# Hymba layer step: two attention groups, cached decode, gated FFN, per-layer embedding

A Trainium2 kernel in Tile, and a series of changes to it. Each change is traced through the code, then its result is given.

The kernel normalises and transposes nine 128-token tiles, projects them to queries, keys and values in two groups, and stores high and low float32r parts in DRAM tiles. Prompt attention runs as a software pipeline in `run`: `scores` for one unit, `flip` (transposes) `lag` units later, `outputs` two units after that, and `finish` once per head pair. The generator `decode` handles the eight cached sequences, and `advance` interleaves it with the projection and attention generators. TensorE multiplies and transposes into PSUM, ScalarE and VectorE empty it and split results into two parts, and GpSimd does SBUF-only work. Tile pools give every tag a fixed number of slots, and dependencies tracked per tile order writers, readers and slot reuse; output projection, gated FFN, embedding gate and final norm follow.

## The kernel

This version passes the check below.

~~~python
from contextlib import ExitStack
from itertools import zip_longest
import numpy as np
import concourse.bacc as _bacc
import concourse.bass as bass
import concourse.tile as tile
from concourse import mybir
from concourse._compat import with_exitstack
from concourse.bass_utils import run_bass_kernel_spmd as _run
from concourse.masks import make_identity
F32 = mybir.dt.float32
F32R = mybir.dt.float32r
BF16 = mybir.dt.bfloat16
AF = mybir.ActivationFunctionType
ALU = mybir.AluOpType
AX = mybir.AxisListType
PSUM = bass.MemoryType.PSUM
DRAM = bass.MemoryType.DRAM
P = 128
D = 1024
KT = 8
NP = 8
NT = 9
HD = 64
DFF = 2816
EPS = 1e-6
NEG = -1e30
LATE = 3
OB, TB = 1, 1
def interleave(main, side, ratio):
    due = 0.0
    for _ in main:
        due += ratio
        while due >= 1.0:
            due -= 1.0
            if next(side, "end") == "end":
                due = float("-inf")
    for _ in side:
        pass
@with_exitstack
def tile_hymba_step(
    ctx: ExitStack,
    tc: tile.TileContext,
    x_prompt: bass.AP,
    x_sample: bass.AP,
    p_prompt: bass.AP,
    p_sample: bass.AP,
    cache_sb_k: bass.AP,
    cache_sb_v: bass.AP,
    cache_cb_k: bass.AP,
    cache_cb_v: bass.AP,
    g_mix: bass.AP,
    w_in: bass.AP,
    rel: bass.AP,
    rel_new: bass.AP,
    g_out_sb: bass.AP,
    g_out_cb: bass.AP,
    w_out: bass.AP,
    g_ffn: bass.AP,
    w_gate: bass.AP,
    w_up: bass.AP,
    w_down: bass.AP,
    g_ple: bass.AP,
    w_ple_gate: bass.AP,
    w_ple_proj: bass.AP,
    g_final: bass.AP,
    consts: bass.AP,
    y_prompt: bass.AP,
    y_sample: bass.AP,
    sb_k_p: bass.AP,
    sb_v_p: bass.AP,
    cb_k_p: bass.AP,
    cb_v_p: bass.AP,
    sb_k_s: bass.AP,
    sb_v_s: bass.AP,
    cb_k_s: bass.AP,
    cb_v_s: bass.AP,
):
    nc = tc.nc
    V, A, G, T = nc.vector, nc.scalar, nc.gpsimd, nc.tensor
    cst = ctx.enter_context(tc.tile_pool(name="cst", bufs=1))
    dram = ctx.enter_context(tc.tile_pool(name="dram", bufs=1, space=DRAM))
    ident = cst.tile([P, P], F32, name="ident")
    make_identity(nc, ident)
    identb = cst.tile([P, P], BF16, name="identb")
    V.tensor_copy(identb, ident)
    maskb = cst.tile([P, P], BF16, name="maskb")
    G.memset(maskb, 0.0)
    G.affine_select(out=maskb, in_=maskb, pattern=[[-1, P]], compare_op=ALU.is_ge, fill=NEG, base=-1,
                    channel_multiplier=1)
    nhalf = cst.tile([P, 16], F32, name="nhalf")
    V.memset(nhalf, -0.5)
    g_out = cst.tile([P, KT], F32, name="g_out")
    zero = cst.tile([P, P], F32, name="zero")
    V.memset(zero, 0.0)
    x_tok = [x_prompt[0, t * P : (t + 1) * P, :] for t in range(NP)] + [x_sample.rearrange("b i d -> (b i) d")]
    p_tok = [p_prompt[0, 0, t * P : (t + 1) * P, :] for t in range(NP)] + [
        p_sample[0].rearrange("b i d -> (b i) d")
    ]
    y_tok = [y_prompt[0, t * P : (t + 1) * P, :] for t in range(NP)] + [y_sample.rearrange("b i d -> (b i) d")]
    def mm3(out, ah, al, bh, bl, start, stop):
        T.matmul(out, lhsT=ah, rhs=bh, start=start, stop=False)
        T.matmul(out, lhsT=ah, rhs=bl, start=False, stop=False)
        T.matmul(out, lhsT=al, rhs=bh, start=False, stop=stop)
    def sub(eng, out, a, hi):
        eng.tensor_tensor(out, a, hi.bitcast(F32), op=ALU.subtract)
    def rstd_of(pool, ss, n, scale, tag):
        r = pool.tile([P, n], F32, name="r_" + tag, tag="r_" + tag)
        V.tensor_scalar(r[:, :n], ss, scale, EPS, op0=ALU.mult, op1=ALU.add)
        G.tensor_tensor(r[:, :n], r[:, :n], nhalf[:, :n], op=ALU.pow)
        return r
    def load_row(pool, src, tag):
        t_ = pool.tile([P, D], F32, name="row_" + tag, tag=tag)
        nc.sync.dma_start(t_, src.broadcast_to([P, D]))
        return t_
    class Chunks:
        def __init__(self, pool, pre, width, raws, pairs):
            self.pool, self.pre, self.width, self.raws, self.pairs = pool, pre, width, raws, pairs
        def raw(self, src, k, n):
            r = self.pool.tile([P, self.width], F32, name=self.pre + "raw", tag=self.pre + "raw", bufs=self.raws)
            v = r[:, : k * n].rearrange("p (k n) -> p k n", k=k)
            nc.sync.dma_start(v, src)
            return v
        def pair(self, k, n):
            out = []
            for part in ("hi", "lo"):
                t_ = self.pool.tile([P, self.width], F32R, name=self.pre + part, tag=self.pre + part, bufs=self.pairs)
                out.append(t_[:, : k * n].rearrange("p (k n) -> p k n", k=k))
            return out
        def parts(self, v, k, n, cuts, eng=None):
            h, l = self.pair(k, n)
            s = k // cuts
            for i in range(cuts):
                o = slice(i * s, (i + 1) * s)
                A.copy(h[:, o], v[:, o])
                sub(eng or G, l[:, o], v[:, o], h[:, o])
            return h, l
        def load(self, src, k, n, cuts=2):
            return self.parts(self.raw(src, k, n), k, n, cuts)
    def cols(w, c, n=256):
        return w[:, c * n : (c + 1) * n].rearrange("(k p) c -> p k c", p=P)
    class Transposed:
        def __init__(self):
            self.t = [[[None, None] for g in range(3)] for n in "hl"]
        def add(self, pool, half, name):
            for n in range(2):
                for g in range(3):
                    self.t[n][g][half] = pool.tile([P, KT // 2, 384], F32R, name=f"{name}{'hl'[n]}{g}{half}")
        def rows(self, g, k):
            return [self.t[n][g][k // 4][:, k % 4] for n in range(2)]
        def tok(self, t, k):
            g, o = divmod(t, 3)
            return [v[:, o * P : (o + 1) * P] for v in self.rows(g, k)]
        def dst(self, t, half):
            g, o = divmod(t, 3)
            return [self.t[n][g][half][:, :, o * P : (o + 1) * P] for n in range(2)]
    def transposed(pst, h, hT, t):
        for half in range(2):
            dh, dl = hT.dst(t, half)
            pt = pst.tile([P, 512], F32, name="pt", tag="T")
            for j in range(4):
                c = (half * 4 + j) * P
                T.transpose(pt[:, j * P : (j + 1) * P], h[:, c : c + P], ident)
            pv = pt.rearrange("p (k n) -> p k n", k=4)
            A.copy(dh, pv)
            sub(V, dl, pv, dh)
    def normed(pool, x, g_row, t, bufs=2):
        h = pool.tile([P, D], F32, name="hrow", tag="hrow", bufs=bufs)
        ss = pool.tile([P, 1], F32, name="ss", tag="ss")
        A.activation(h, x, AF.Square, accum_out=ss)
        r = rstd_of(pool, ss, 1, 1.0 / D, "n")
        V.scalar_tensor_tensor(h, x, r[:, 0:1], g_row, op0=ALU.mult, op1=ALU.mult)
        return h
    qkT = [[[dram.tile([4, P, NT * P], F32, name=f"{nm}T{g}{n}") for n in "hl"] for nm in "qk"] for g in range(2)]
    vhl = [dram.tile([2, NT * P, 512], F32, name=f"v{g}") for g in range(2)]
    mixp = [dram.tile([NP * P, P], F32, name=f"mixp{i}") for i in range(8)]
    proj = dram.tile([NT * P, D], F32, name="proj")
    mixs = [dram.tile([8 * P, HD], F32, name=f"mixs{i}") for i in range(2)]
    kv_prompt = {(0, 1): sb_k_p, (0, 2): sb_v_p, (1, 1): cb_k_p, (1, 2): cb_v_p}
    kv_sample = {(0, 1): sb_k_s, (0, 2): sb_v_s, (1, 1): cb_k_s, (1, 2): cb_v_s}
    def qkv_group(grp, ch, hT, stg, pso, pst):
        def parts(n, src, scale=1.0):
            hl = [stg.tile([P, 384], F32R, name=f"st{x}", tag=f"st{x}")[:, :n] for x in "hl"]
            if scale == 1.0:
                A.copy(hl[0], src)
                sub(V, hl[1], src, hl[0])
            else:
                A.activation(hl[0], src, AF.Copy, scale=scale)
                V.scalar_tensor_tensor(hl[1], src, scale, hl[0].bitcast(F32), op0=ALU.mult, op1=ALU.subtract)
            return [x.bitcast(F32) for x in hl]
        def transposed_out(w, c, g, hl):
            for x in range(2):
                nc.sync.dma_start(qkT[grp][w][x][c, :, g * 384 : (g + 1) * 384], hl[x])
        order = [(w, c) for w in (1, 2, 0) for c in range(2)]
        for i, (w, c) in enumerate(order):
                if i == 0:
                    nxt = ch.load(cols(w_in[0], (grp * 3 + w) * 2 + c), KT, 256, 4)
                wh, wl = nxt
                if i + 1 < len(order):
                    w2, c2 = order[i + 1]
                    nxt = ch.load(cols(w_in[0], (grp * 3 + w2) * 2 + c2), KT, 256, 2)
                if w == 0:
                    for pr in range(2):
                        m = slice(pr * P, (pr + 1) * P)
                        for g in range(3):
                            ps = pso.tile([P, 384], F32, name="ps", tag="O")
                            for k in range(KT):
                                mm3(ps, wh[:, k, m], wl[:, k, m], *hT.rows(g, k), k == 0, k == KT - 1)
                            transposed_out(0, c * 2 + pr, g, parts(384, ps, HD**-0.5))
                            yield
                    continue
                for g in range(3):
                    st = stg.tile([P, 3, 256], F32, name="st", tag="st", bufs=2)
                    for o in range(3):
                        ps = pso.tile([P, 256], F32, name="ps", tag="O")
                        for k in range(KT):
                            mm3(ps, *hT.tok(g * 3 + o, k), wh[:, k], wl[:, k], k == 0, k == KT - 1)
                        (V.tensor_copy if o % 2 else A.copy)(st[:, o], ps)
                        if o < 2:
                            yield
                    if w == 1:
                        for pr in range(2):
                            pt = pst.tile([P, 384], F32, name="pt", tag="T")
                            for o in range(3):
                                T.transpose(pt[:, o * P : (o + 1) * P], st[:, o, pr * P : (pr + 1) * P], ident)
                            transposed_out(1, c * 2 + pr, g, parts(384, pt))
                    else:
                        sv = stg.tile([P, 12, 2, HD], F32R, name="sv", tag="sv", bufs=1)
                        flat = st.rearrange("p t (h d) -> p (t h) d", d=HD)
                        A.copy(sv[:, :, 0, :], flat)
                        sub(G, sv[:, :, 1, :], flat, sv[:, :, 0, :])
                        nc.sync.dma_start(
                            vhl[grp][c, g * 384 : (g + 1) * 384, :].rearrange("(t p) n -> p t n", p=P),
                            sv.bitcast(F32).rearrange("p (t h) x d -> p t (h x d)", t=3),
                        )
                    first = 4 if grp else 0
                    ts_ = [t for t in range(g * 3, g * 3 + 3) if first <= t < NP]
                    if ts_:
                        lo, hi = ts_[0], ts_[-1] + 1
                        nc.sync.dma_start(
                            kv_prompt[grp, w][0, 0, (lo - first) * P : (hi - first) * P, c * 4 : c * 4 + 4, :]
                            .rearrange("(t p) h d -> p t (h d)", p=P),
                            st[:, lo - g * 3 : hi - g * 3],
                        )
                    if g == 2:
                        nc.sync.dma_start(
                            kv_sample[grp, w][0, :, :, c * 4 : c * 4 + 4, :].rearrange("b i h d -> (b i) (h d)"),
                            st[:, 2],
                        )
                    yield
    def decode(ch, dk):
        sel = dk.tile([P, 2, P], F32, name="sel")
        nc.sync.dma_start(sel, consts[:, 0:256].rearrange("p (a b) -> p a b", a=2))
        causal = dk.tile([P, 16], F32, name="causal")
        nc.sync.dma_start(causal, consts[:, 256:272])
        bias = dk.tile([P, 528], F32, name="bias")
        nc.sync.dma_start(bias, rel_new)
        new = {}
        def sample(grp, what):
            if what == "v":
                t_ = dk.tile([P, 2, 4, 2, HD], F32R, name="sv")
                nc.sync.dma_start(t_.bitcast(F32).rearrange("p c h x d -> p c (h x d)"),
                                  vhl[grp][:, NP * P :, :].rearrange("c p n -> p c n"))
                new[grp, what] = [t_[:, :, :, x, :] for x in range(2)]
                return
            for x in range(2):
                t_ = dk.tile([P, 4, P], F32R, name=f"s{what}{x}", tag=f"s{what}{x}")
                nc.sync.dma_start(t_.bitcast(F32), qkT[grp]["qk".index(what)][x][:, :, NP * P :].rearrange("c p n -> p c n"))
                new.setdefault((grp, what), []).append(t_)
        for what in "qkv":
            sample(0, what)
        qbd = []
        for i in range(2):
            pair = [dk.tile([P, 4, P], F32R, name=f"qbd{i}{j}") for j in range(2)]
            for t_ in pair:
                G.tensor_copy(t_, zero.unsqueeze(1).broadcast_to([P, 4, P]))
            qbd.append(pair)
        yield
        nkc = [4, 2]
        batch = [{"grp": grp, "b": b} for grp in range(2) for b in range(8)]
        seq = []
        for n in range(17):
            ks = [("k", n, c) for c in range(nkc[batch[n]["grp"]])] if n < 16 else []
            vs = [("v", n - 1, c) for c in range(nkc[batch[n - 1]["grp"]])] if n else []
            for pieces in zip_longest(ks, vs):
                seq += [x for x in pieces if x]
        raws, split = {}, {}
        def fetch(i):
            kind, n, c = seq[i]
            grp, b = batch[n]["grp"], batch[n]["b"]
            src = ((cache_sb_k, cache_cb_k) if kind == "k" else (cache_sb_v, cache_cb_v))[grp]
            src = src[0, b, c * 256 : (c + 1) * 256]
            raws[i] = ch.raw(src.rearrange("(n p) h d -> p n (h d)", p=P), 2, 512)
        def prepare(i):
            kind, n, c = seq[i]
            st, raw = batch[n], raws.pop(i)
            grp, b = st["grp"], st["b"]
            last = c == nkc[grp] - 1
            if kind == "v":
                h, l = ch.parts(raw, 2, 512, 1)
                first = [st["wn"]] if c == 0 else []
                split[i] = h, l, flip(first + [st["w"][:, n * P : (n + 1) * P] for n in (2 * c, 2 * c + 1)])
                return
            if c == 0:
                qT = new[grp, "q"]
                q = st["q"] = qbd[n % 2]
                for part in range(2):
                    for half in range(2):
                        s = slice(half * 64, half * 64 + 64)
                        flat = q[part].rearrange("p a b -> p (a b)")[s]
                        dst = bass.AP(
                            tensor=flat.tensor,
                            offset=flat[:, half * 16 : half * 16 + 1].offset,
                            ap=[flat.ap[0], [160, 4], [1, 16]],
                        )
                        G.tensor_copy(dst, qT[part][s, :, b * 16 : b * 16 + 16].bitcast(F32))
                st["w"] = dk.tile([P, nkc[grp] * 256 + 16], F32, name="wdec", tag="w", bufs=2)
                st["mx"] = None
            nk = 272 if last else 256
            kh, kl = ch.pair(4, nk)
            for m in range(2):
                pt = ps["d"].tile([P, 512], F32, name="pt", tag="T")
                for pr in range(4):
                    T.transpose(pt[:, pr * P : (pr + 1) * P], raw[:, m, pr * P : (pr + 1) * P], ident)
                pv = pt.rearrange("p (k n) -> p k n", k=4)
                A.copy(kh[:, :, m * P : (m + 1) * P], pv)
                sub(V, kl[:, :, m * P : (m + 1) * P], pv, kh[:, :, m * P : (m + 1) * P])
            if last:
                kT = new[grp, "k"]
                G.tensor_copy(kh[:, :, 256:272], kT[0][:, :, b * 16 : b * 16 + 16].bitcast(F32))
                G.tensor_copy(kl[:, :, 256:272], kT[1][:, :, b * 16 : b * 16 + 16].bitcast(F32))
                if n == 7:
                    sample(1, "q")
                    sample(1, "k")
            split[i] = kh, kl, None
        def flip(srcs):
            pt = ps["d"].tile([P, 512], F32, name="pt", tag="T")
            for i, src in enumerate(srcs):
                T.transpose(pt[:, i * P : (i + 1) * P], src, ident)
            wt = dk.tile([P, 3, 2, P], F32R, name="wt", tag="wt", bufs=2)[:, : len(srcs)]
            wv = wt.rearrange("p n q (h x i) -> p (n q h) x i", h=4, x=2)
            pv = pt[:, : len(srcs) * P].rearrange("p (m i) -> p m i", i=16)
            A.copy(wv[:, :, 0, :], pv)
            sub(V, wv[:, :, 1, :], pv, wv[:, :, 0, :])
            return wt
        def scores(st, c, kh, kl):
            grp = st["grp"]
            nk = 272 if c == nkc[grp] - 1 else 256
            q, w = st["q"], st["w"][:, c * 256 : c * 256 + nk]
            sc = ps["s"].tile([P, 512], F32, name="sdec", tag="S")[:, :nk]
            for pr in range(4):
                mm3(sc, q[0][:, pr], q[1][:, pr], kh[:, pr], kl[:, pr], pr == 0, pr == 3)
            if grp == 0:
                A.activation(w, sc, AF.Sigmoid)
            else:
                mx = dk.tile([P, 1], F32, name="mx", tag="mx", bufs=4)
                V.tensor_tensor_reduce(w, sc, bias[:, c * 256 : c * 256 + nk], 1.0,
                                       -3e38 if st["mx"] is None else st["mx"], ALU.add, ALU.max, accum_out=mx)
                st["mx"] = mx
        def weights(st):
            n_old = nkc[st["grp"]] * 256
            n_all = n_old + 16
            if st["grp"] == 0:
                w = st["w"]
                G.tensor_tensor(w[:, n_old:], w[:, n_old:], causal, op=ALU.mult)
                keep = dk.tile([P, n_all], F32, name="keep", tag="keep", bufs=1)
                G.tensor_scalar(keep, w, -1.0, 1.0, op0=ALU.mult, op1=ALU.add)
                rev = keep[:, ::-1]
                V.tensor_tensor_scan(rev, rev, zero[:, 0:1].to_broadcast([P, n_all]), 1.0, op0=ALU.mult, op1=ALU.add)
                V.tensor_tensor(w[:, : n_all - 1], w[:, : n_all - 1], keep[:, 1:], op=ALU.mult)
                st["rs"] = None
            else:
                w, mx = st["w"], st["mx"]
                sm = dk.tile([P, 1], F32, name="sm", tag="sm", bufs=2)
                rs = dk.tile([P, 1], F32, name="rs", tag="rs", bufs=2)
                V.tensor_scalar(mx, mx, -1.0, None, op0=ALU.mult)
                A.activation(w, w, AF.Exp, bias=mx, accum_out=sm)
                V.reciprocal(rs, sm)
                st["rs"] = rs
            wn = dk.tile([P, P], F32, name="wn", tag="wn", bufs=2)
            G.tensor_copy(wn, zero[:, :P])
            b = st["b"]
            G.tensor_copy(wn[:, b * 16 : b * 16 + 16], st["w"][:, n_old:])
            st["wn"] = wn
        def outputs(st, c, vh, vl, wt):
            if c == 0:
                st["acc"] = ps["a"].tile([P, 2, 256], F32, name="acc", tag="A")
            acc, last = st["acc"], nkc[st["grp"]] - 1
            def add(wt_, vh_, vl_, first, last):
                for q in range(2):
                    s = wt_[:, q]
                    T.matmul(acc[:, q], lhsT=s, rhs=vh_[:, q], start=(first and q == 0), stop=False)
                    T.matmul(acc[:, q], lhsT=s, rhs=vl_[:, q], start=False, stop=(last and q == 1))
            if c == 0:
                add(wt[:, 0], *new[st["grp"], "v"], True, False)
                if st["grp"] == 0 and st["b"] == 7:
                    sample(1, "v")
            for n in range(2):
                add(wt[:, n + (c == 0)], *[v[:, n].rearrange("p (q c) -> p q c", q=2) for v in (vh, vl)], False, c == last and n == 1)
        def finish(st):
            b, acc = st["b"], st["acc"]
            own = dk.tile([P, 2, 64], F32, name="own", tag="own", bufs=2)
            av = acc.rearrange("p q (h d) -> p q h d", h=4)
            for h in range(4):
                s = slice(h * 32, h * 32 + 32)
                (V.tensor_copy if h % 2 else A.copy)(own[s], av[s, :, h, :])
            po = ps["d"].tile([P, 64], F32, name="po", tag="T")
            for q in range(2):
                T.matmul(po, lhsT=sel[:, q], rhs=own[:, q], start=(q == 0), stop=(q == 1))
            ss = dk.tile([P, 1], F32, name="ssd", tag="ssd", bufs=2)
            on = dk.tile([P, 64], F32, name="on", tag="on", bufs=2)
            ow = dk.tile([P, 64], F32, name="ow", tag="ow", bufs=2)
            if st["rs"] is not None:
                V.tensor_scalar(on, po, st["rs"], None, op0=ALU.mult)
            else:
                V.tensor_copy(on, po)
            A.activation(ow, on, AF.Square, accum_out=ss)
            r = rstd_of(dk, ss, 1, 1.0 / HD, "d")
            V.tensor_scalar(ow, on, r[:, 0:1], None, op0=ALU.mult)
            nc.sync.dma_start(mixs[st["grp"]][b * P : (b + 1) * P, :], ow)
        fetch(0)
        fetch(1)
        prepare(0)
        for i, (kind, n, c) in enumerate(seq):
            if i + 2 < len(seq):
                fetch(i + 2)
            late = i + 1 < len(seq) and seq[i + 1][2] == 0 and kind == "k"
            if i + 1 < len(seq) and not late:
                prepare(i + 1)
            h, l, wt = split.pop(i)
            if kind == "k":
                scores(batch[n], c, h, l)
                if c == nkc[batch[n]["grp"]] - 1:
                    weights(batch[n])
            else:
                outputs(batch[n], c, h, l, wt)
                if c == nkc[batch[n]["grp"]] - 1:
                    finish(batch[n])
            if late:
                prepare(i + 1)
            yield
    def attention(ap_, ps, lag):
        def prepare(p8):
            grp, pr = divmod(p8, 4)
            st = {"pr": pr, "grp": grp}
            if grp:
                st["rs"] = ap_.tile([P, NP, 2], F32, name="rsum", tag="rsum", bufs=2)
            return st
        def head(st, hh):
            grp, pr = st["grp"], st["pr"]
            hs = slice(hh * 64, hh * 64 + 64)
            (qh, ql), (kh, kl) = [[qkT[grp][w][x][pr] for x in range(2)] for w in range(2)]
            hd = {}
            for nm, parts in (("qq", (ql, qh) if hh else (qh, ql)), ("kkh", (kh, kh))):
                t_ = ap_.tile([P, D], F32R, name=nm, tag=nm, bufs=2)
                for i in range(2):
                    nc.sync.dma_start(t_[i * 64 : i * 64 + 64].bitcast(F32), parts[i][hs, :D])
                hd[nm] = t_
            if hh == 0:
                st["kl"] = ap_.tile([P, D], F32R, name="kl", tag="kl", bufs=2)
                nc.sync.dma_start(st["kl"].bitcast(F32), kl[:, :D])
            hd["kl"], hd["qh"] = st["kl"][hs], hd["qq"][hs]
            vv = ap_.tile([P, NP, 2, HD], F32R, name="vv", tag="vv", bufs=2)
            hc = ((pr % 2) * 2 + hh) * P
            nc.sync.dma_start(
                vv.bitcast(F32).rearrange("p t x d -> p t (x d)"),
                vhl[grp][pr // 2, : NP * P, hc : hc + P].rearrange("(t p) n -> p t n", p=P),
            )
            hd["v"] = vv
            if st["grp"]:
                toep = ap_.tile([P, D], F32, name="toep", tag="keepa", bufs=3)[:, :640]
                nc.sync.dma_start(toep, rel[st["pr"] * 2 + hh])
                G.memset(toep[0:64, 576:640], NEG)
                G.memset(toep[64:128, 0:64], NEG)
                hd["toep"] = toep
            st[hh] = hd
        def scores(st, hh, t):
            grp, hd = st["grp"], st[hh]
            kb0 = max(0, t - 4) if grp else 0
            n = (t + 1 - kb0) * P
            w = ap_.tile([P, D], F32, name="w", tag="wa", bufs=lag + 1)[:, :n]
            cut = {5: 384, 6: 512, 7: 512, 8: 512}.get(n // P, n)
            qs = slice(t * P, (t + 1) * P)
            mx = None
            for lo, hi in ((0, cut), (cut, n)):
                if lo == hi:
                    break
                sc = ps["s"].tile([P, 512], F32, name="S", tag="S")[:, : hi - lo]
                kc = slice(kb0 * P + lo, kb0 * P + hi)
                diag = not grp and hi == n
                T.matmul(sc, lhsT=hd["qq"][:, qs], rhs=hd["kkh"][:, kc], start=True, stop=False)
                T.matmul(sc, lhsT=hd["qh"][:, qs], rhs=hd["kl"][:, kc], start=False, stop=not diag)
                if diag:
                    T.matmul(sc[:, hi - lo - P :], lhsT=identb, rhs=maskb, start=False, stop=True)
                if not grp:
                    A.activation(w[:, lo:hi], sc, AF.Sigmoid)
                else:
                    m = ap_.tile([P, 1], F32, name="mxp", tag="mxp", bufs=6)
                    V.tensor_tensor_reduce(w[:, lo:hi], sc, hd["toep"][:, 640 - n + lo : 640 - n + hi], 1.0,
                                           -3e38 if mx is None else mx, ALU.add, ALU.max, accum_out=m)
                    mx = m
            if not grp:
                keep = ap_.tile([P, D], F32, name="keep", tag="keepa", bufs=3)[:, :n]
                V.tensor_scalar(keep, w, -1.0, 1.0, op0=ALU.mult, op1=ALU.add)
                rev = keep[:, ::-1]
                V.tensor_tensor_scan(rev, rev, zero[:, 0:1].to_broadcast([P, n]), 1.0, op0=ALU.mult, op1=ALU.add)
                G.tensor_tensor(w[:, : n - 1], w[:, : n - 1], keep[:, 1:], op=ALU.mult)
            else:
                V.tensor_scalar(mx, mx, -1.0, None, op0=ALU.mult)
                A.activation(w, w, AF.Exp, bias=mx, accum_out=st["rs"][:, t, hh : hh + 1])
            return w
        def flip(st, hh, t, w):
            grp = st["grp"]
            g = t // 2
            kb0 = max(0, t - 4) if grp else 0
            base = max(0, 2 * g - 4) if grp else 0
            if t % 2 == 0:
                st["wt"] = [ap_.tile([P, 8, 256], F32R, name=f"wt{n}", tag=f"wta{n}", bufs=2) for n in "hl"]
            wth, wtl = st["wt"]
            nb = t + 1 - kb0
            for c0 in range(0, nb, 4):
                c1 = min(c0 + 4, nb)
                pt = ps["t"].tile([P, 512], F32, name="pt", tag="T")
                for c in range(c0, c1):
                    T.transpose(pt[:, (c - c0) * P : (c - c0 + 1) * P], w[:, c * P : (c + 1) * P], ident)
                pv = pt[:, : (c1 - c0) * P].rearrange("p (k n) -> p k n", n=P)
                ks = slice(kb0 + c0 - base, kb0 + c1 - base)
                qs = slice((t % 2) * P, (t % 2) * P + P)
                A.copy(wth[:, ks, qs], pv)
                sub(V, wtl[:, ks, qs], pv, wth[:, ks, qs])
            return st["wt"]
        def outputs(st, hh, g, wt):
            wth, wtl = wt
            grp = st["grp"]
            og, gq = divmod(g, 2)
            base = max(0, 2 * g - 4) if grp else 0
            nkb = 2 * g + 2 - base
            if gq == 0:
                st["po"] = ps["o"].tile([P, 512], F32, name="po", tag="O")
            po = st["po"]
            order = [2 * g] + [kb for kb in range(base, 2 * g + 2) if kb != 2 * g]
            for i, kb in enumerate(order):
                c0, c1 = 0, 256
                if kb == 2 * g + 1:
                    c0 = P
                if grp and kb == 2 * g - 4:
                    c1 = P
                vs = st[hh]["v"][:, kb].rearrange("p a d -> p (a d)")
                dst = po[:, gq * 256 + c0 : gq * 256 + c1]
                T.matmul(dst, lhsT=vs, rhs=wth[:, kb - base, c0:c1], start=(i == 0), stop=False)
                T.matmul(dst, lhsT=vs, rhs=wtl[:, kb - base, c0:c1], start=False, stop=(i == nkb - 1))
            if gq == 1:
                if hh == 0 and og == 0:
                    st["ob"] = ap_.tile([P, D], F32, name="ob", tag="ob", bufs=OB)
                own, other = slice(hh * 64, hh * 64 + 64), slice(64 - hh * 64, 128 - hh * 64)
                tmp = ap_.tile([P, 512], F32, name="obt", tag="obt", bufs=TB)
                A.copy(tmp[own], po[other])
                V.tensor_tensor(st["ob"][own, og * 512 : og * 512 + 512], po[own], tmp[own], op=ALU.add)
        def finish(st):
            pr, grp, ob = st["pr"], st["grp"], st["ob"]
            osb = ap_.tile([P, NP, P], F32, name="osb", tag="osb", bufs=1)
            on = ap_.tile([P, NP, P], F32, name="on", tag="on", bufs=1)
            for og in range(2):
                pt = ps["t"].tile([P, 512], F32, name="pt", tag="T")
                for j in range(4):
                    o = (og * 4 + j) * P
                    T.transpose(pt[:, j * P : (j + 1) * P], ob[:, o : o + P], ident)
                h = slice(og * 4, og * 4 + 4)
                A.copy(osb[:, h], pt.rearrange("p (t c) -> p t c", t=4))
                A.activation(on[:, h], osb[:, h], AF.Square)
            ss = ap_.tile([P, 2 * NP], F32, name="sso", tag="sso", bufs=2)
            V.tensor_reduce(ss, on.rearrange("p t (h d) -> p (t h) d", h=2), axis=AX.X, op=ALU.add)
            if grp:
                rs = st["rs"].rearrange("p t h -> p (t h)")
                V.reciprocal(rs, rs)
                V.tensor_tensor(ss, ss, rs, op=ALU.mult)
                V.tensor_tensor(ss, ss, rs, op=ALU.mult)
                r = rstd_of(ap_, ss, 2 * NP, 1.0 / HD, "o")
                G.tensor_tensor(r, r, rs, op=ALU.mult)
            else:
                r = rstd_of(ap_, ss, 2 * NP, 1.0 / HD, "o")
            for og in range(2):
                h, r8 = slice(og * 4, og * 4 + 4), r[:, og * 8 : og * 8 + 8]
                G.tensor_tensor(on[:, h].rearrange("p t (h d) -> p (t h) d", h=2),
                                osb[:, h].rearrange("p t (h d) -> p (t h) d", h=2),
                                r8.unsqueeze(2).broadcast_to([P, 8, HD]), op=ALU.mult)
            nc.sync.dma_start(mixp[grp * 4 + pr][:, :].rearrange("(t p) c -> p t c", p=P), on)
        def run(p8s):
            units = [(pr, hh, t) for pr in p8s for hh in range(2) for t in range(NP)]
            ws, wts = {}, {}
            for i in range(len(units) + lag + 3 + 2):
                if i < len(units):
                    pr, hh, t = units[i]
                    if t == 3:
                        if hh == 0:
                            head(st[pr], 1)
                        elif pr < 7:
                            st[pr + 1] = prepare(pr + 1)
                            head(st[pr + 1], 0)
                    ws[i] = scores(st[pr], hh, t)
                j = i - lag
                if 0 <= j < len(units):
                    pr, hh, t = units[j]
                    wts[j] = flip(st[pr], hh, t, ws.pop(j))
                k = j - 2
                if 0 <= k < len(units):
                    pr, hh, t = units[k]
                    wt = wts.pop(k)
                    if t % 2:
                        outputs(st[pr], hh, t // 2, wt)
                m = k - 1
                if 0 <= m < len(units) and units[m][1:] == (1, NP - 1):
                    finish(st[units[m][0]])
                yield
        st = {0: prepare(0)}
        head(st[0], 0)
        return run
    left, right = ExitStack(), ExitStack()
    ps = {}
    def pool(stack, name, side, bufs=1):
        return stack.enter_context(tc.tile_pool(name=name, bufs=bufs, side=side, reuse_waits="tile"))
    def banks(stack, side, **n):
        for k, m in n.items():
            ps[k] = stack.enter_context(
                tc.tile_pool(name=f"ps_{k}_{len(pool_names)}", bufs=m, space=PSUM, side=side, reuse_waits="tile")
            )
            pool_names.append(k)
    pool_names = []
    def advance(main, side, ratio, steps=None):
        due, n = 0.0, 0
        while steps is None or n < steps:
            if next(main, "end") == "end":
                break
            n += 1
            due += ratio
            while due >= 1.0:
                due -= 1.0
                next(side, None)
        return n
    banks(right, "right", d=2, a=1)
    banks(left, "left", t=2, o=2, s=1)
    ch = Chunks(pool(left, "w1", "left"), "w", 2048, 1, 2)
    hp = pool(left, "h1", "left")
    stg = pool(left, "stg", "left", 2)
    hT = Transposed()
    hT.add(hp, 0, "hT")
    hT.add(hp, 1, "hT")
    with tc.tile_pool(name="x1", bufs=2, side="right") as xp:
        for t in range(NT):
            x = xp.tile([P, D], F32, name="x", tag="x", bufs=4)
            nc.sync.dma_start(x, x_tok[t])
            if t == 0:
                g_row = load_row(xp, g_mix[0:1, :], "grow")
            transposed(ps["t"], normed(xp, x, g_row, t, 3), hT, t)
    for _ in qkv_group(0, ch, hT, stg, ps["o"], ps["t"]):
        pass
    for i, g in enumerate((g_out_sb, g_out_cb)):
        nc.sync.dma_start(g_out[:, i * 4 : i * 4 + 4], g.rearrange("o (k p) -> p (o k)", p=P))
    dstack = ExitStack()
    dp = pool(dstack, "dA", "right")
    dec = decode(Chunks(dp, "d", 1088, 2, 2), dp)
    advance(qkv_group(1, ch, hT, stg, ps["o"], ps["t"]), dec, 0.9)
    left.close()
    banks(left, "left", s=2, t=2, o=1)
    at = pool(left, "at", "left")
    att = attention(at, ps, 3)(range(8))
    pstack = ExitStack()
    pp = pool(pstack, "pp", "left", 2)
    def embed():
        wc = Chunks(pp, "p", 1024, 1, 2)
        wj = [wc.load(w_ple_proj[0][:, c * 512 : c * 512 + 512].rearrange("(k p) c -> p k c", p=P), 2, 512)
              for c in range(2)]
        for t in range(NT):
            pn = pp.tile([P, 256], F32, name="pn", tag="pn")
            nc.sync.dma_start(pn, p_tok[t])
            pt = ps["t"].tile([P, 512], F32, name="pt", tag="T")
            for j in range(2):
                T.transpose(pt[:, j * P : (j + 1) * P], pn[:, j * P : (j + 1) * P], ident)
            pT = [pp.tile([P, 2, P], F32R, name=f"pT{n}", tag=f"pT{n}") for n in "hl"]
            pv = pt[:, :256].rearrange("p (k n) -> p k n", k=2)
            A.copy(pT[0], pv)
            sub(V, pT[1], pv, pT[0])
            for c in range(2):
                ps_ = ps["s"].tile([P, 512], F32, name="pj", tag="S")
                for k in range(2):
                    mm3(ps_, pT[0][:, k], pT[1][:, k], wj[c][0][:, k], wj[c][1][:, k], k == 0, k == 1)
                o = pp.tile([P, 512], F32, name="pjo", tag="pjo", bufs=1)
                A.copy(o, ps_)
                nc.sync.dma_start(proj[t * P : (t + 1) * P, c * 512 : c * 512 + 512], o)
                yield
    def both(a, b, start, ratio):
        due = 0.0
        for n, _ in enumerate(a):
            yield
            if n < start:
                continue
            due += ratio
            while due >= 1.0:
                due -= 1.0
                next(b, None)
    pj = embed()
    advance(both(att, pj, 4, 0.5), dec, 0.4, 4 * 2 * NP)
    for _ in pj:
        pass
    pstack.close()
    advance(att, dec, 0.7, 44)
    for _ in dec:
        pass
    dstack.close()
    right.close()
    hT = Transposed()
    hT.add(pool(ctx, "h3", "right"), 0, "hU")
    xr = pool(ctx, "xr", "right")
    x1 = [xr.tile([P, D], F32, name=f"x1_{t}") for t in range(NT)]
    mp = pool(dstack, "mp", "right", 2)
    wp = Chunks(pool(dstack, "wA", "right"), "w", 1024, 1, 2)
    banks(dstack, "right", m=2)
    ms = [None]
    def mix(k):
        if k % 4 == 0:
            ms[0] = mp.tile([P, 512], F32, name="ms", tag="ms", bufs=1)
            for b in range(8):
                nc.sync.dma_start(ms[0][b * 16 : b * 16 + 16, :].rearrange("p (h d) -> p h d", h=8),
                                  mixs[k // 4][b * P : (b + 1) * P, :].rearrange("(h i) d -> i h d", h=8))
        for g in range(3):
            n = min(3, NP - g * 3)
            m = mp.tile([P, 3, P], F32, name="mixn", tag="mixn", bufs=3)
            nc.sync.dma_start(m[:, :n], mixp[k][g * 384 : g * 384 + n * P, :].rearrange("(t p) c -> p t c", p=P))
            pt = ps["m"].tile([P, 384], F32, name="pt", tag="M")
            for o in range(3):
                t = g * 3 + o
                src = m[:, o] if t < NP else ms[0][:, (k % 4) * P : (k % 4 + 1) * P]
                T.transpose(pt[:, o * P : (o + 1) * P], src, ident)
            h, l = hT.rows(g, k)
            gk = g_out[:, k : k + 1]
            A.activation(h, pt, AF.Copy, scale=gk)
            V.scalar_tensor_tensor(l, pt, gk, h.bitcast(F32), op0=ALU.mult, op1=ALU.subtract)
            yield
    def half_out():
        for k in range(4):
            yield from mix(k)
        for c in range(4):
            wh, wl = wp.load(w_out[0, :512, c * 256 : (c + 1) * 256].rearrange("(k p) c -> p k c", p=P), 4, 256)
            for t in range(NT):
                if c == 0:
                    nc.sync.dma_start(x1[t], x_tok[t])
                acc = ps["m"].tile([P, 256], F32, name="acc", tag="M")
                for k in range(4):
                    mm3(acc, *hT.tok(t, k), wh[:, k], wl[:, k], k == 0, k == 3)
                xs = x1[t][:, c * 256 : (c + 1) * 256]
                V.tensor_tensor(xs, xs, acc, op=ALU.add)
                yield
    side = half_out()
    advance(att, side, 1.5)
    left.close()
    hT.add(pool(ctx, "h3b", "left"), 1, "hU")
    gr = pool(ctx, "gr", "left")
    lstack = ExitStack()
    p3 = pool(lstack, "ph3", "left", 2)
    wo = Chunks(p3, "o", 1024, 1, 4)
    w_b = [
        wo.parts(wo.raw(w_out[0, 512:, c * 256 : c * 256 + 256].rearrange("(k p) c -> p k c", p=P), 4, 256), 4, 256, 1)
        for c in range(4)
    ]
    for k in range(4, 8):
        for _ in mix(k):
            next(side, None)
    for _ in side:
        pass
    dstack.close()
    ch = Chunks(pool(ctx, "w3", "right"), "w", 2048, 2, 2)
    ps_o = ctx.enter_context(tc.tile_pool(name="p3o", bufs=4, space=PSUM, reuse_waits="tile"))
    ps_t = ctx.enter_context(tc.tile_pool(name="p3t", bufs=2, space=PSUM, reuse_waits="tile"))
    g_row = load_row(gr, g_ffn[0:1, :], "grow")
    nxt = ch.load(cols(w_gate[0], 0), KT, 256)
    for t in range(NT):
        for half in range(2):
            acc = ps_o.tile([P, 512], F32, name="acc", tag="O")
            for c in range(2):
                wh, wl = w_b[half * 2 + c]
                for k in range(4):
                    mm3(acc[:, c * 256 : c * 256 + 256], *hT.tok(t, 4 + k), wh[:, k], wl[:, k], k == 0, k == 3)
            xs = x1[t][:, half * 512 : half * 512 + 512]
            V.tensor_tensor(xs, xs, acc, op=ALU.add)
        transposed(ps_t, normed(p3, x1[t], g_row, t), hT, t)
    lstack.close()
    p5 = pool(ctx, "ph5", "left")
    with tc.tile_pool(name="ph4", bufs=2) as p4:
        def gated(cf, w, sg, ready=None):
            wh, wl = ready or ch.load(cols((w_gate, w_up)[w][0], cf), KT, 256)
            if w == 0:
                out = (p4.tile([P, 2, NT * P], F32, name="sg", tag="sg", bufs=1),)
            else:
                out = tuple(p4.tile([P, 2, NT * P], F32R, name=f"act{n}", tag=f"act{n}", bufs=1) for n in "hl")
            for f, g in ((0, 0), (0, 1), (1, 0), (1, 1), (0, 2), (1, 2)):
                    ps = ps_o.tile([P, 384], F32, name="ps", tag="O")
                    for k in range(KT):
                        mm3(ps, wh[:, k, f * P : (f + 1) * P], wl[:, k, f * P : (f + 1) * P], *hT.rows(g, k),
                            k == 0, k == KT - 1)
                    s = slice(g * 384, (g + 1) * 384)
                    t_ = p4.tile([P, 384], F32, name="tmp", tag="tmp")
                    if w == 0:
                        A.activation(t_, ps, AF.Sigmoid)
                        V.tensor_tensor(out[0][:, f, s], t_, ps, op=ALU.mult)
                    else:
                        V.tensor_tensor(t_, sg[:, f, s], ps, op=ALU.mult)
                        A.copy(out[0][:, f, s], t_)
                        sub(G, out[1][:, f, s], t_, out[0][:, f, s])
            return out
        def down(cf, act, w, last=None):
            wh, wl = w
            for t in range(NT):
                s = slice(t * P, (t + 1) * P)
                for half in range(2):
                    o = slice(half * 512, half * 512 + 512)
                    ps = ps_o.tile([P, 512], F32, name="ps", tag="O")
                    for f in range(2):
                        mm3(ps, act[0][:, f, s], act[1][:, f, s], wh[:, f, o], wl[:, f, o], f == 0, f == 1)
                    V.tensor_tensor(x1[t][:, o], x1[t][:, o], ps, op=ALU.add)
                if last:
                    last(t)
        def down_weights(cf):
            return ch.load(w_down[0, cf * 256 : (cf + 1) * 256, :].rearrange("(f p) c -> p f c", p=P), 2, D)
        def gate_weights(c):
            return ch.load(cols(w_ple_gate[0], c), KT, 256, 2)
        ss = [p5.tile([P, 4], F32, name=f"ss{t}") for t in range(NT)]
        def gate(c, w, t):
            o = slice(c * 256, (c + 1) * 256)
            pj = p5.tile([P, 256], F32, name="pj", tag="pj", bufs=4)
            nc.sync.dma_start(pj, proj[t * P : (t + 1) * P, o])
            ps = ps_o.tile([P, 256], F32, name="ps", tag="O")
            for k in range(KT):
                mm3(ps, *hT.tok(t, k), w[0][:, k], w[1][:, k], k == 0, k == KT - 1)
            sg = p5.tile([P, 256], F32, name="sgp", tag="sgp", bufs=2)
            A.activation(sg, ps, AF.Sigmoid)
            V.tensor_tensor(sg, sg, pj, op=ALU.mult)
            (V if c == 3 else G).tensor_tensor(x1[t][:, o], x1[t][:, o], sg, op=ALU.add)
            A.activation(sg, x1[t][:, o], AF.Square, accum_out=ss[t][:, c : c + 1])
        ncf = DFF // 256
        act = None
        for cf in range(ncf):
            sg = gated(cf, 0, None, nxt if cf == 0 else None)[0]
            if act is not None:
                down(cf - 1, act, down_weights(cf - 1))
            act = gated(cf, 1, sg)
        w_d = down_weights(ncf - 1)
        w_g = gate_weights(0)
        g_row = load_row(gr, g_ple[0:1, :], "grow")
        def close(t):
            transposed(ps_t, normed(p4, x1[t], g_row, t), hT, t)
            if t >= LATE:
                gate(0, w_g, t - LATE)
        down(ncf - 1, act, w_d, close)
        for t in range(NT - LATE, NT):
            gate(0, w_g, t)
    gf_row = load_row(gr, g_final[0:1, :], "grow")
    for c in range(1, 4):
        w_g = gate_weights(c)
        for t in range(NT):
            gate(c, w_g, t)
            if c == 2:
                part = p5.tile([P, 1], F32, name="part", tag="part", bufs=NT)
                V.tensor_reduce(part, ss[t][:, 0:3], axis=AX.X, op=ALU.add)
                V.tensor_scalar(ss[t][:, 0:1], part, 1.0 / D, EPS, op0=ALU.mult, op1=ALU.add)
                G.tensor_tensor(x1[t][:, :768], x1[t][:, :768], gf_row[:, :768], op=ALU.mult)
            if c == 3:
                r = p5.tile([P, 1], F32, name="r", tag="r", bufs=4)
                V.scalar_tensor_tensor(r, ss[t][:, 3:4], 1.0 / D, ss[t][:, 0:1], op0=ALU.mult, op1=ALU.add)
                G.tensor_tensor(r, r, nhalf[:, 0:1], op=ALU.pow)
                V.tensor_tensor(x1[t][:, 768:], x1[t][:, 768:], gf_row[:, 768:], op=ALU.mult)
                V.tensor_scalar(x1[t], x1[t], r[:, 0:1], None, op0=ALU.mult)
                nc.sync.dma_start(y_tok[t], x1[t])
INPUTS = (
    "x_prompt", "x_sample", "p_prompt", "p_sample", "cache_sb_k", "cache_sb_v", "cache_cb_k", "cache_cb_v",
    "g_mix", "w_in", "rel_table", "g_out_sb", "g_out_cb", "w_out", "g_ffn", "w_gate", "w_up", "w_down",
    "g_ple", "w_ple_gate", "w_ple_proj", "g_final",
)
OUT_SHAPES = (
    (1, 1024, 1024), (8, 16, 1024),
    (1, 1, 1024, 8, 64), (1, 1, 1024, 8, 64), (1, 1, 512, 8, 64), (1, 1, 512, 8, 64),
    (1, 8, 16, 8, 64), (1, 8, 16, 8, 64), (1, 8, 16, 8, 64), (1, 8, 16, 8, 64),
)
def _consts():
    c = np.zeros((P, 272), np.float32)
    for h in range(4):
        for x in range(2):
            for i in range(16):
                for q in range(2):
                    c[h * 32 + x * 16 + i, q * P + (q * 4 + h) * 16 + i] = 1.0
    for h in range(8):
        for i in range(16):
            c[h * 16 + i, 256 : 256 + i] = 1.0
    return c
def kernel(**inputs):
    arrays = {}
    for n in INPUTS:
        a = np.ascontiguousarray(np.asarray(inputs[n]))
        if n == "rel_table":
            a = np.pad(a[0, ::-1, :].T, ((0, 0), (639 - 128, 0)), mode="edge")
            a = np.ascontiguousarray(np.lib.stride_tricks.sliding_window_view(a, 640, axis=1)[:, 127::-1])
        elif n == "g_final":
            a = a.reshape(1, D)
        arrays[n] = a
        if n == "rel_table":
            arrays["rel_new"] = np.ascontiguousarray(a[:, :16, :528].reshape(P, 528))
    arrays["consts"] = _consts()
    nc = _bacc.Bacc("TRN2", target_bir_lowering=False, num_devices=1)
    aps = {
        n: nc.dram_tensor(f"in_{n}", a.shape, mybir.dt.from_np(a.dtype), kind="ExternalInput").ap()
        for n, a in arrays.items()
    }
    outs = [
        nc.dram_tensor(f"out_{i}", s, F32, kind="ExternalOutput").ap() for i, s in enumerate(OUT_SHAPES)
    ]
    with tile.TileContext(nc, schedule_with_timeline_sim=True) as tc:
        tile_hymba_step(tc, *aps.values(), *outs)
    r = _run(nc, [{f"in_{n}": a for n, a in arrays.items()}], core_ids=[0])
    return tuple(r.results[0][f"out_{i}"] for i in range(len(OUT_SHAPES)))
~~~

## The check

Each version is built for the chip and then run in the instruction-level simulator with its race detector on. The run must end, and the outputs must be finite and agree with the reference within bounds. A version can fail by a data race (a PSUM bank conflict among them), a semaphore race, a deadlock, NaN or inf, wrong values, a read of memory that it has not written, or a refusal by the build. The simulator fills memory that was never written with NaN and refuses most reads of bytes that still belong to an earlier tile. Tile gives a tile its slot at its first write; tiles of one tag take their slots in the order in which the code first writes them, while other ready work may be reordered; a deadlock over slots is found when the kernel is built.

## Change 1, to the kernel above

~~~diff
--- before.py
+++ after.py
@@ -27,6 +27,7 @@
 NEG = -1e30
 LATE = 3
 OB, TB = 1, 1
+LAG = 4
 def interleave(main, side, ratio):
     due = 0.0
     for _ in main:
@@ -468,7 +469,7 @@
             )
             hd["v"] = vv
             if st["grp"]:
-                toep = ap_.tile([P, D], F32, name="toep", tag="keepa", bufs=3)[:, :640]
+                toep = ap_.tile([P, (7 + hh) * P], F32, name="toep", tag=f"keep{2 + hh}")[:, :640]
                 nc.sync.dma_start(toep, rel[st["pr"] * 2 + hh])
                 G.memset(toep[0:64, 576:640], NEG)
                 G.memset(toep[64:128, 0:64], NEG)
@@ -478,7 +479,7 @@
             grp, hd = st["grp"], st[hh]
             kb0 = max(0, t - 4) if grp else 0
             n = (t + 1 - kb0) * P
-            w = ap_.tile([P, D], F32, name="w", tag="wa", bufs=lag + 1)[:, :n]
+            w = ap_.tile([P, (t + 1) * P], F32, name="w", tag=f"wa{t}")[:, :n]
             cut = {5: 384, 6: 512, 7: 512, 8: 512}.get(n // P, n)
             qs = slice(t * P, (t + 1) * P)
             mx = None
@@ -500,7 +501,7 @@
                                            -3e38 if mx is None else mx, ALU.add, ALU.max, accum_out=m)
                     mx = m
             if not grp:
-                keep = ap_.tile([P, D], F32, name="keep", tag="keepa", bufs=3)[:, :n]
+                keep = ap_.tile([P, (5 + t % 4) * P], F32, name="keep", tag=f"keep{t % 4}")[:, :n]
                 V.tensor_scalar(keep, w, -1.0, 1.0, op0=ALU.mult, op1=ALU.add)
                 rev = keep[:, ::-1]
                 V.tensor_tensor_scan(rev, rev, zero[:, 0:1].to_broadcast([P, n]), 1.0, op0=ALU.mult, op1=ALU.add)
@@ -515,7 +516,7 @@
             kb0 = max(0, t - 4) if grp else 0
             base = max(0, 2 * g - 4) if grp else 0
             if t % 2 == 0:
-                st["wt"] = [ap_.tile([P, 8, 256], F32R, name=f"wt{n}", tag=f"wta{n}", bufs=2) for n in "hl"]
+                st["wt"] = [ap_.tile([P, 6 + g % 2 * 2, 256], F32R, name=f"wt{n}", tag=f"wta{n}{g % 2}") for n in "hl"]
             wth, wtl = st["wt"]
             nb = t + 1 - kb0
             for c0 in range(0, nb, 4):
@@ -532,12 +533,9 @@
         def outputs(st, hh, g, wt):
             wth, wtl = wt
             grp = st["grp"]
-            og, gq = divmod(g, 2)
             base = max(0, 2 * g - 4) if grp else 0
             nkb = 2 * g + 2 - base
-            if gq == 0:
-                st["po"] = ps["o"].tile([P, 512], F32, name="po", tag="O")
-            po = st["po"]
+            po = ps["t"].tile([P, 512], F32, name="pt", tag="T")
             order = [2 * g] + [kb for kb in range(base, 2 * g + 2) if kb != 2 * g]
             for i, kb in enumerate(order):
                 c0, c1 = 0, 256
@@ -546,16 +544,15 @@
                 if grp and kb == 2 * g - 4:
                     c1 = P
                 vs = st[hh]["v"][:, kb].rearrange("p a d -> p (a d)")
-                dst = po[:, gq * 256 + c0 : gq * 256 + c1]
+                dst = po[:, c0:c1]
                 T.matmul(dst, lhsT=vs, rhs=wth[:, kb - base, c0:c1], start=(i == 0), stop=False)
                 T.matmul(dst, lhsT=vs, rhs=wtl[:, kb - base, c0:c1], start=False, stop=(i == nkb - 1))
-            if gq == 1:
-                if hh == 0 and og == 0:
-                    st["ob"] = ap_.tile([P, D], F32, name="ob", tag="ob", bufs=OB)
-                own, other = slice(hh * 64, hh * 64 + 64), slice(64 - hh * 64, 128 - hh * 64)
-                tmp = ap_.tile([P, 512], F32, name="obt", tag="obt", bufs=TB)
-                A.copy(tmp[own], po[other])
-                V.tensor_tensor(st["ob"][own, og * 512 : og * 512 + 512], po[own], tmp[own], op=ALU.add)
+            if hh == 0 and g == 0:
+                st["ob"] = ap_.tile([P, D], F32, name="ob", tag="ob", bufs=OB)
+            own, other = slice(hh * 64, hh * 64 + 64), slice(64 - hh * 64, 128 - hh * 64)
+            tmp = ap_.tile([P, 256], F32, name="obt", tag="obt", bufs=2)
+            A.copy(tmp[own], po[other, :256])
+            V.tensor_tensor(st["ob"][own, g * 256 : g * 256 + 256], po[own, :256], tmp[own], op=ALU.add)
         def finish(st):
             pr, grp, ob = st["pr"], st["grp"], st["ob"]
             osb = ap_.tile([P, NP, P], F32, name="osb", tag="osb", bufs=1)
@@ -661,9 +658,9 @@
     dec = decode(Chunks(dp, "d", 1088, 2, 2), dp)
     advance(qkv_group(1, ch, hT, stg, ps["o"], ps["t"]), dec, 0.9)
     left.close()
-    banks(left, "left", s=2, t=2, o=1)
+    banks(left, "left", s=2, t=3)
     at = pool(left, "at", "left")
-    att = attention(at, ps, 3)(range(8))
+    att = attention(at, ps, LAG)(range(8))
     pstack = ExitStack()
     pp = pool(pstack, "pp", "left", 2)
     def embed():
~~~

The change gives `toep`, `keep`, `w` and `wt` single-buffer tags of fitted widths, moves attention outputs from `ps["o"]` to tag `T` and sets the lag to 4. Two things are to be checked: whether `toep` and `keep` tiles sharing `keep2` and `keep3` can each be released before the next one's first write is needed, and whether three `T` slots serve both `flip` and `outputs`.

Write a unit of `run` as (pair, hh, t). At unit (3, 1, 3) the branch `elif pr < 7:` calls `head(st[pr + 1], 0)`, so pair 4's `toep` is first written there, in `keep2`, which has one slot. Its readers are the `V.tensor_tensor_reduce` calls of units (4, 0, 0) to (4, 0, 7). Unit (3, 1, 6) still belongs to the first group, and its `keep`, tagged `keep{t % 4}`, comes later in `keep2`.

That `keep` therefore waits until (4, 0, 7) has read `toep`. Unit (4, 0, 6) must also read `toep`, and it writes its `w` in `wa6`, again one slot, held by the `w` of (3, 1, 6). That `w` is free only after `flip` has transposed it. The transposes follow the `G.tensor_tensor` that multiplies `w` by `keep[:, 1:]`, the tile that has no slot. The circle is closed.

The three `T` slots take no part: `flip`, `outputs` and `finish` each fill and empty a `pt` within one call. The schedule still cannot pass `keep2`.

Verdict: it deadlocks.

Result: the version deadlocked.

~~~text
DeadlockException: Deadlock detected!
Tile mixn_10267 (needed by I-10268, InstDMACopy from kernel.py::725) is waiting for a slot of tag 'mixn' (without tag= or offset=, a tile's tag is its name) of pool 'mp' (bufs=3); all of that tag's slots are held by mixn_10188, mixn_10230, mixn_10238.
Tile wraw_11359 (needed by I-11360, InstDMACopy from kernel.py::123) is waiting for a slot of tag 'wraw' (without tag= or offset=, a tile's tag is its name) of pool 'wA' (bufs=1); all of that tag's slots are held by wraw_11118.
Tile whi_11120 (needed by I-11122, InstTensorCopy from kernel.py::136) is waiting for a slot of tag 'whi' (without tag= or offset=, a tile's tag is its name) of pool 'wA' (bufs=2); all of that tag's slots are held by whi_10508, whi_10836.
[cut]
~~~

## Change 2, to the kernel above

~~~diff
--- before.py
+++ after.py
@@ -467,18 +467,22 @@
                 vhl[grp][pr // 2, : NP * P, hc : hc + P].rearrange("(t p) n -> p t n", p=P),
             )
             hd["v"] = vv
-            if st["grp"]:
-                toep = ap_.tile([P, D], F32, name="toep", tag="keepa", bufs=3)[:, :640]
-                nc.sync.dma_start(toep, rel[st["pr"] * 2 + hh])
-                G.memset(toep[0:64, 576:640], NEG)
-                G.memset(toep[64:128, 0:64], NEG)
-                hd["toep"] = toep
             st[hh] = hd
+            if st["grp"] and (pr or hh):
+                bias(st, hh)
+        def bias(st, hh):
+            toep = ap_.tile([P, (7 + hh) * P], F32, name="toep", tag=f"keep{2 + hh}")[:, :640]
+            nc.sync.dma_start(toep, rel[st["pr"] * 2 + hh])
+            G.memset(toep[0:64, 576:640], NEG)
+            G.memset(toep[64:128, 0:64], NEG)
+            st[hh]["toep"] = toep
         def scores(st, hh, t):
             grp, hd = st["grp"], st[hh]
+            if grp and "toep" not in hd:
+                bias(st, hh)
             kb0 = max(0, t - 4) if grp else 0
             n = (t + 1 - kb0) * P
-            w = ap_.tile([P, D], F32, name="w", tag="wa", bufs=lag + 1)[:, :n]
+            w = ap_.tile([P, (t + 1) * P], F32, name="w", tag=f"wa{t}")[:, :n]
             cut = {5: 384, 6: 512, 7: 512, 8: 512}.get(n // P, n)
             qs = slice(t * P, (t + 1) * P)
             mx = None
@@ -500,7 +504,7 @@
                                            -3e38 if mx is None else mx, ALU.add, ALU.max, accum_out=m)
                     mx = m
             if not grp:
-                keep = ap_.tile([P, D], F32, name="keep", tag="keepa", bufs=3)[:, :n]
+                keep = ap_.tile([P, (5 + t % 4) * P], F32, name="keep", tag=f"keep{t % 4}")[:, :n]
                 V.tensor_scalar(keep, w, -1.0, 1.0, op0=ALU.mult, op1=ALU.add)
                 rev = keep[:, ::-1]
                 V.tensor_tensor_scan(rev, rev, zero[:, 0:1].to_broadcast([P, n]), 1.0, op0=ALU.mult, op1=ALU.add)
~~~

The change gives `w` one tag per `t`, puts `toep` in `keep2` and `keep3`, and moves its load into `bias`, called from `head` or from `scores`. Two things are to be checked: whether the resized tags of pool `at` fit in SBUF beside `pp` and `dA`, and whether each `toep` takes its slot only after the `keep` tiles written before it can be released.

The four `keep{t % 4}` tags hold (5 + 6 + 7 + 8) × 128 floats, 13 KiB per partition, where three `keepa` slots held 12. The tags `wa0` to `wa7` hold 36 × 128 floats, 18 KiB, where four `wa` slots held 16 with the lag at 3. `at` also keeps 32 KiB of `qq`, `kkh`, `kl` and `vv`, 32 KiB of `wt`, 14 KiB of `ob`, `obt`, `osb` and `on`, and half a KiB of small tiles: 109.5 KiB.

`dA` is still open with about 70.2 KiB, 25.5 of it from its `Chunks`, and `cst` takes 1.6. The Trainium skill's SBUF page gives about 208 KiB usable, so under 27 KiB remain. `pp` needs five `Chunks` tiles of 4 KiB, two `pn` (2 KiB), four `pT` (4 KiB) and one `pjo` (2 KiB): 28 KiB.

The order over `keep2` is sound: pair 4's first `toep` is written in `scores` at t = 0, after the last `keep`. The pool `pp` has no room all the same.

Verdict: the build refuses it.

Result: the version was refused by the build.

~~~text
ValueError: Not enough space for pool "pp" with 28 kb per partition, max_allocated=0 in MemoryType.SB. There was 26.59375 kb per partition left
  Pool allocated at kernel.py:625
  line 920, in kernel: tile_hymba_step(tc, *aps.values(), *outs)
~~~

## Change 3, to the kernel above

~~~diff
--- before.py
+++ after.py
@@ -27,6 +27,7 @@
 NEG = -1e30
 LATE = 3
 OB, TB = 1, 1
+LAG = 4
 def interleave(main, side, ratio):
     due = 0.0
     for _ in main:
@@ -467,18 +468,22 @@
                 vhl[grp][pr // 2, : NP * P, hc : hc + P].rearrange("(t p) n -> p t n", p=P),
             )
             hd["v"] = vv
-            if st["grp"]:
-                toep = ap_.tile([P, D], F32, name="toep", tag="keepa", bufs=3)[:, :640]
-                nc.sync.dma_start(toep, rel[st["pr"] * 2 + hh])
-                G.memset(toep[0:64, 576:640], NEG)
-                G.memset(toep[64:128, 0:64], NEG)
-                hd["toep"] = toep
             st[hh] = hd
+            if st["grp"] and (pr or hh):
+                bias(st, hh)
+        def bias(st, hh):
+            toep = ap_.tile([P, (7 + hh) * P], F32, name="toep", tag=f"keep{2 + hh}")[:, :640]
+            nc.sync.dma_start(toep, rel[st["pr"] * 2 + hh])
+            G.memset(toep[0:64, 576:640], NEG)
+            G.memset(toep[64:128, 0:64], NEG)
+            st[hh]["toep"] = toep
         def scores(st, hh, t):
             grp, hd = st["grp"], st[hh]
+            if grp and "toep" not in hd:
+                bias(st, hh)
             kb0 = max(0, t - 4) if grp else 0
             n = (t + 1 - kb0) * P
-            w = ap_.tile([P, D], F32, name="w", tag="wa", bufs=lag + 1)[:, :n]
+            w = ap_.tile([P, (t + 1) * P], F32, name="w", tag=f"wa{t}")[:, :n]
             cut = {5: 384, 6: 512, 7: 512, 8: 512}.get(n // P, n)
             qs = slice(t * P, (t + 1) * P)
             mx = None
@@ -500,7 +505,7 @@
                                            -3e38 if mx is None else mx, ALU.add, ALU.max, accum_out=m)
                     mx = m
             if not grp:
-                keep = ap_.tile([P, D], F32, name="keep", tag="keepa", bufs=3)[:, :n]
+                keep = ap_.tile([P, (5 + t % 4) * P], F32, name="keep", tag=f"keep{t % 4}")[:, :n]
                 V.tensor_scalar(keep, w, -1.0, 1.0, op0=ALU.mult, op1=ALU.add)
                 rev = keep[:, ::-1]
                 V.tensor_tensor_scan(rev, rev, zero[:, 0:1].to_broadcast([P, n]), 1.0, op0=ALU.mult, op1=ALU.add)
@@ -515,7 +520,7 @@
             kb0 = max(0, t - 4) if grp else 0
             base = max(0, 2 * g - 4) if grp else 0
             if t % 2 == 0:
-                st["wt"] = [ap_.tile([P, 8, 256], F32R, name=f"wt{n}", tag=f"wta{n}", bufs=2) for n in "hl"]
+                st["wt"] = [ap_.tile([P, 6 + g % 2 * 2, 256], F32R, name=f"wt{n}", tag=f"wta{n}{g % 2}") for n in "hl"]
             wth, wtl = st["wt"]
             nb = t + 1 - kb0
             for c0 in range(0, nb, 4):
@@ -532,12 +537,9 @@
         def outputs(st, hh, g, wt):
             wth, wtl = wt
             grp = st["grp"]
-            og, gq = divmod(g, 2)
             base = max(0, 2 * g - 4) if grp else 0
             nkb = 2 * g + 2 - base
-            if gq == 0:
-                st["po"] = ps["o"].tile([P, 512], F32, name="po", tag="O")
-            po = st["po"]
+            po = ps["t"].tile([P, 512], F32, name="pt", tag="T")
             order = [2 * g] + [kb for kb in range(base, 2 * g + 2) if kb != 2 * g]
             for i, kb in enumerate(order):
                 c0, c1 = 0, 256
@@ -546,16 +548,15 @@
                 if grp and kb == 2 * g - 4:
                     c1 = P
                 vs = st[hh]["v"][:, kb].rearrange("p a d -> p (a d)")
-                dst = po[:, gq * 256 + c0 : gq * 256 + c1]
+                dst = po[:, c0:c1]
                 T.matmul(dst, lhsT=vs, rhs=wth[:, kb - base, c0:c1], start=(i == 0), stop=False)
                 T.matmul(dst, lhsT=vs, rhs=wtl[:, kb - base, c0:c1], start=False, stop=(i == nkb - 1))
-            if gq == 1:
-                if hh == 0 and og == 0:
-                    st["ob"] = ap_.tile([P, D], F32, name="ob", tag="ob", bufs=OB)
-                own, other = slice(hh * 64, hh * 64 + 64), slice(64 - hh * 64, 128 - hh * 64)
-                tmp = ap_.tile([P, 512], F32, name="obt", tag="obt", bufs=TB)
-                A.copy(tmp[own], po[other])
-                V.tensor_tensor(st["ob"][own, og * 512 : og * 512 + 512], po[own], tmp[own], op=ALU.add)
+            if hh == 0 and g == 0:
+                st["ob"] = ap_.tile([P, D], F32, name="ob", tag="ob", bufs=OB)
+            own, other = slice(hh * 64, hh * 64 + 64), slice(64 - hh * 64, 128 - hh * 64)
+            tmp = ap_.tile([P, 256], F32, name="obt", tag="obt", bufs=2)
+            A.copy(tmp[own], po[other, :256])
+            V.tensor_tensor(st["ob"][own, g * 256 : g * 256 + 256], po[own, :256], tmp[own], op=ALU.add)
         def finish(st):
             pr, grp, ob = st["pr"], st["grp"], st["ob"]
             osb = ap_.tile([P, NP, P], F32, name="osb", tag="osb", bufs=1)
@@ -661,9 +662,9 @@
     dec = decode(Chunks(dp, "d", 1088, 2, 2), dp)
     advance(qkv_group(1, ch, hT, stg, ps["o"], ps["t"]), dec, 0.9)
     left.close()
-    banks(left, "left", s=2, t=2, o=1)
+    banks(left, "left", s=2, t=3)
     at = pool(left, "at", "left")
-    att = attention(at, ps, 3)(range(8))
+    att = attention(at, ps, LAG)(range(8))
     pstack = ExitStack()
     pp = pool(pstack, "pp", "left", 2)
     def embed():
~~~

The change loads `toep` through `bias` into `keep2` or `keep3`, gives `w` and `wt` single-buffer tags, moves attention outputs to tag `T`, and sets the lag to 4. Two things are to be checked: whether `toep` of the second group's first pair follows the last `keep` tile in `keep2`, and whether each `wt` tile's readers in `outputs` finish before `flip` needs its slot again.

Write a unit of `run` as (pair, hh, t). For pair 4 with hh 0, `st["pr"]` is 0, so `if st["grp"] and (pr or hh):` is false and the early `head` at (3, 1, 3) writes no `toep`. `bias` runs from `scores` at (4, 0, 0), after (3, 1, 6) wrote and read the last `keep` in `keep2`. The next `toep` there is loaded at (4, 1, 3), after the last reader (4, 0, 7). In `keep3` the first load, at (4, 0, 3), follows the `keep` of (3, 1, 7). Each slot's holder needs only earlier units.

`wt` alternates by `g % 2`. `flip` takes the slot again at t = 2g + 4, while `outputs` of g stands one step earlier, beside `flip` of t = 2g + 3. Even g needs at most 6 key blocks and odd g at most 8, as allocated. `wa{t}` returns after 8 units and is read after 4.

Each `T` tile is filled and emptied within one call; banks are 2 + 3 + 3 = 8. `keep` and `w` add 3 KiB and `wt` gives back 4, so `pp` fits.

Verdict: it passes the check.

Result: the version passed the check.

## Change 4, on top of change 3

~~~diff
--- before.py
+++ after.py
@@ -27,7 +27,7 @@
 NEG = -1e30
 LATE = 3
 OB, TB = 1, 1
-LAG = 4
+LAG, RAWS, PT = 5, 2, 2
 def interleave(main, side, ratio):
     due = 0.0
     for _ in main:
@@ -115,10 +115,11 @@
         nc.sync.dma_start(t_, src.broadcast_to([P, D]))
         return t_
     class Chunks:
-        def __init__(self, pool, pre, width, raws, pairs):
+        def __init__(self, pool, pre, width, raws, pairs, raw_width=None):
             self.pool, self.pre, self.width, self.raws, self.pairs = pool, pre, width, raws, pairs
+            self.raw_width = raw_width or width
         def raw(self, src, k, n):
-            r = self.pool.tile([P, self.width], F32, name=self.pre + "raw", tag=self.pre + "raw", bufs=self.raws)
+            r = self.pool.tile([P, self.raw_width], F32, name=self.pre + "raw", tag=self.pre + "raw", bufs=self.raws)
             v = r[:, : k * n].rearrange("p (k n) -> p k n", k=k)
             nc.sync.dma_start(v, src)
             return v
@@ -468,22 +469,18 @@
                 vhl[grp][pr // 2, : NP * P, hc : hc + P].rearrange("(t p) n -> p t n", p=P),
             )
             hd["v"] = vv
+            if st["grp"]:
+                toep = ap_.tile([P, D], F32, name="toep", tag="keepa", bufs=3)[:, :640]
+                nc.sync.dma_start(toep, rel[st["pr"] * 2 + hh])
+                G.memset(toep[0:64, 576:640], NEG)
+                G.memset(toep[64:128, 0:64], NEG)
+                hd["toep"] = toep
             st[hh] = hd
-            if st["grp"] and (pr or hh):
-                bias(st, hh)
-        def bias(st, hh):
-            toep = ap_.tile([P, (7 + hh) * P], F32, name="toep", tag=f"keep{2 + hh}")[:, :640]
-            nc.sync.dma_start(toep, rel[st["pr"] * 2 + hh])
-            G.memset(toep[0:64, 576:640], NEG)
-            G.memset(toep[64:128, 0:64], NEG)
-            st[hh]["toep"] = toep
         def scores(st, hh, t):
             grp, hd = st["grp"], st[hh]
-            if grp and "toep" not in hd:
-                bias(st, hh)
             kb0 = max(0, t - 4) if grp else 0
             n = (t + 1 - kb0) * P
-            w = ap_.tile([P, (t + 1) * P], F32, name="w", tag=f"wa{t}")[:, :n]
+            w = ap_.tile([P, D], F32, name="w", tag="wa", bufs=lag + 1)[:, :n]
             cut = {5: 384, 6: 512, 7: 512, 8: 512}.get(n // P, n)
             qs = slice(t * P, (t + 1) * P)
             mx = None
@@ -589,7 +586,7 @@
         def run(p8s):
             units = [(pr, hh, t) for pr in p8s for hh in range(2) for t in range(NP)]
             ws, wts = {}, {}
-            for i in range(len(units) + lag + 3 + 2):
+            for i in range(len(units) + lag + 2 + 2):
                 if i < len(units):
                     pr, hh, t = units[i]
                     if t == 3:
@@ -603,7 +600,7 @@
                 if 0 <= j < len(units):
                     pr, hh, t = units[j]
                     wts[j] = flip(st[pr], hh, t, ws.pop(j))
-                k = j - 2
+                k = j - 1
                 if 0 <= k < len(units):
                     pr, hh, t = units[k]
                     wt = wts.pop(k)
@@ -659,8 +656,8 @@
         nc.sync.dma_start(g_out[:, i * 4 : i * 4 + 4], g.rearrange("o (k p) -> p (o k)", p=P))
     dstack = ExitStack()
     dp = pool(dstack, "dA", "right")
-    dec = decode(Chunks(dp, "d", 1088, 2, 2), dp)
-    advance(qkv_group(1, ch, hT, stg, ps["o"], ps["t"]), dec, 0.9)
+    dec = decode(Chunks(dp, "d", 1088, RAWS, 2, 1024), dp)
+    advance(qkv_group(1, ch, hT, stg, ps["o"], ps["t"]), dec, 0.8)
     left.close()
     banks(left, "left", s=2, t=3)
     at = pool(left, "at", "left")
@@ -677,7 +674,7 @@
             pt = ps["t"].tile([P, 512], F32, name="pt", tag="T")
             for j in range(2):
                 T.transpose(pt[:, j * P : (j + 1) * P], pn[:, j * P : (j + 1) * P], ident)
-            pT = [pp.tile([P, 2, P], F32R, name=f"pT{n}", tag=f"pT{n}") for n in "hl"]
+            pT = [pp.tile([P, 2, P], F32R, name=f"pT{n}", tag=f"pT{n}", bufs=PT) for n in "hl"]
             pv = pt[:, :256].rearrange("p (k n) -> p k n", k=2)
             A.copy(pT[0], pv)
             sub(V, pT[1], pv, pT[0])
~~~

The change returns `toep` to `keepa` and `w` to `wa`, raises the lag to 5, runs `outputs` one unit after `flip`, and narrows the decode raw tiles. Two things are to be checked: whether `run` with `k = j - 1` still reaches every `outputs` and `finish` after the `flip` they need, and whether `keepa`, `keep0` to `keep3` and `wa` fit in SBUF beside `pp` and `dA`.

`units` has 8 × 2 × 8 = 128 entries, and with the lag at 5 the loop runs 137 steps, so `j` reaches 131, `k` 130 and `m` 129. Every unit meets `flip` one step before its `outputs`. When `outputs` handles g, `flip` in the same step has begun g + 1, which lies in the other `g % 2` slot. `finish` of a pair falls at the next pair's t = 0, before that pair's `ob` is written at t = 1. The loop holds.

In `at`, `toep` returns to `keepa` with three slots of 4 KiB, 12 KiB, but `keep` still uses `keep0` to `keep3`, 13 KiB. `wa` with `bufs=lag + 1` has six slots, 24 KiB. `wt` adds 28, the head tiles 32, `ob`, `obt`, `osb` and `on` 14, small tiles 0.5: 123.5 KiB.

`dA`, with narrower raw tiles, takes about 69.7 KiB and `cst` 1.6. Of the 208 KiB that the Trainium skill's SBUF page calls usable, about 13 remain, while `pp` needs 20 for `Chunks` plus 8, 28 KiB. The pool cannot be placed.

Verdict: the build refuses it.

Result: the version was refused by the build.

~~~text
ValueError: Not enough space for pool "pp" with 28 kb per partition, max_allocated=0 in MemoryType.SB. There was 13.09375 kb per partition left
  Pool allocated at kernel.py:619
  line 914, in kernel: tile_hymba_step(tc, *aps.values(), *outs)
~~~
